# A change to a kernel

A Trainium2 kernel in raw Bass. Each change is traced through the code before it is run; then its result is given, and at the end why.

## The inputs

From the reference program:

~~~python
D_MODEL = 1024
BATCH = 1
SEQ = 512
DEPTH = 2
CHUNK = 64
Q_BLOCK = 128
EPS = 1e-6
NEG_INF = -1e30
MLA_HEADS = 8
QK_NOPE = 64
QK_ROPE = 32
V_HEAD = 64
Q_LORA = 256
KV_LORA = 128
ROPE_THETA = 10000.0
MLA_WIDTH = MLA_HEADS * V_HEAD
POOL_WINDOWS = (2, 4, 8, 16)
POOL_GROUPS = 4
POOL_GROUP_DIM = 64
POOL_WIDTH = POOL_GROUPS * POOL_GROUP_DIM
POOL_MAX_WIN = 16
SGU_BLOCK = 128
SGU_GROUPS = 4
SGU_GROUP_DIM = 64
SGU_WIDTH = SGU_GROUPS * SGU_GROUP_DIM
CONV_K = 3
CONV_WIDTH = 256
N_BRANCH = 4
D_FF = ((8 * D_MODEL + 3 * 256 - 1) // (3 * 256)) * 256
IN_SIZES = (Q_LORA, KV_LORA, QK_ROPE, POOL_WIDTH, SGU_WIDTH, SGU_WIDTH,
            CONV_WIDTH, CONV_WIDTH, CONV_WIDTH, N_BRANCH * D_MODEL)
IN_WIDTH = sum(IN_SIZES)
N_A = DEPTH // 2
N_B = DEPTH - N_A
LEFT_CHUNKS = 8
BAND = (LEFT_CHUNKS + 1) * CHUNK
PAD = LEFT_CHUNKS * CHUNK
D_RNN = D_MODEL
LRU_BLOCKS = 8
LRU_BW = D_RNN // LRU_BLOCKS
CONV_W = 4
LRU_C = 8.0
N_HEADS = 16
HEAD_DIM = D_MODEL // N_HEADS
def setup_inputs(seed=0):
    out = dict(first_inputs(seed))
    for name, value in second_inputs(seed + 1).items():
        if name != "x":
            out[name + "_2"] = value
    return out
def setup_inputs(seed=0):
    import zlib
    import numpy as np
    out = dict(_drawn_inputs(seed))
    spreads = {}
    factors = {'g_cq': 6.738,
     'g_ckv': 4.102,
     'a_norm_2': 4.298,
     'a_conv_b_2': 3.94,
     'a_b_gate_2': 8.0,
     'kv_norm_2': 8.0,
     'k_norm_2': 8.0,
     'b_norm_2': 8.0,
     'b_q_norm_2': 8.0,
     'b_rel_bias_2': 8.0}
    for name, (base, spread) in spreads.items():
        noise = np.random.default_rng([zlib.crc32(name.encode()), seed]).standard_normal(out[name].shape)
        drawn = base * np.exp(spread * noise) if base else spread * noise
        out[name] = __import__('jax').numpy.asarray(drawn.astype(out[name].dtype))
    for name, factor in factors.items():
        out[name] = (out[name] * factor).astype(out[name].dtype)
    return out
~~~

## The kernel

This version passes the check below. Parts that the changes do not touch are left out, as marked.

~~~python
import concourse.bass as bass
from concourse import mybir
from contextlib import ExitStack
F32 = mybir.dt.float32
F32R = mybir.dt.float32r
ALU = mybir.AluOpType
ACT = mybir.ActivationFunctionType
AX = mybir.AxisListType
P = 128
S = 512
# ... lines 11 to 16 stand in the diff
UNIT = 8 * P
WSLOTS = 4
AHEAD = 2
L1 = 2
H1, NOPE, ROPE, VH = 8, 64, 32, 64
QK = NOPE + ROPE
# ... lines 23 to 26 left out
U_LAYER = U_IN + U_SLOTS + U_YA + U_OUT + U_FFN
QK0, UV1 = 14, 16
N_OUT1, N_PART = 2 + 4 + 9 * H1 - 2 + DT, 1 + 3 * H1 - 1 + U_YA
H2, HD2 = 16, 64
QUARTERS = 4
U_AIN, U_AGATE, U_AOUT = 16, 2, DT
U_MLP = QUARTERS * 2 * DT
U_K, U_V, U_Q, U_O = DT, 8, DT, DT
U_SECOND = U_AIN + U_AGATE + U_AOUT + U_MLP + U_K + U_V + U_Q + U_O + U_MLP
NU = L1 * U_LAYER + U_SECOND
# ... lines 37 to 43 left out
VCOL, NV = {}, 0
# ... lines 45 to 47 left out
NORMS = {}
# ... lines 49 to 53 left out
    NORMS[_n] = (len(NORMS), _base, _pbase, _t, _pe)
# ... lines 55 to 58 left out
SPLIT, SRC, _at, _src = {}, {}, 0, 0
# ... lines 60 to 64 left out
    SPLIT[_n], SRC[_n] = _at, _src
    _at += _t
    _src += _t * _v
XDONE = {"post_mix0": 0, "post_ffn0": 8, "post_mix1": 16, "post_ffn1": 24, "a_out": 32, "mlp0": 40, "b_out": 48, "mlp1": 56}
def build(nc, xT, w_all, vecs, cossin, win_fix, pool_w, sgu_wT, sgu_b, sgu_g, bias2, outT):
    base = (nc.sbuf_base + 31) // 32 * 32
    place = [base]
    def at(name, shape, dt, offset):
        return nc.alloc_sbuf_tensor_at(name, shape, dt, offset=offset)
    def room(nbytes):
        o = place[0]
        place[0] += (nbytes + 31) // 32 * 32
        assert place[0] <= nc.sbuf_usable_end, place[0]
        return o
    KB = 1024
    X = at("X", [P, DT, S], F32, room(16 * KB))
    w_hi = at("w_hi", [P, WSLOTS, UNIT], F32R, room(WSLOTS * 4 * KB))
    ow = room(WSLOTS * 4 * KB)
    w_raw = at("w_raw", [P, WSLOTS, UNIT], F32, ow)
    w_lo = at("w_lo", [P, WSLOTS, UNIT], F32R, ow)
# ... lines 85 to 91 stand in the diff
    K1 = at("K1", [P, DT, S], F32, o1 + 16 * KB)
    Mp = at("Mp", [P, DT, S], F32, o1)
    G0 = at("G0", [P, DT, S], F32, o1 + 16 * KB)
    M_hi = at("M_hi", [P, DT, S], F32R, o1)
    M_lo = at("M_lo", [P, DT, S], F32R, o1 + 16 * KB)
# ... lines 97 to 103 left out
    o3 = room(30 * KB)
# ... lines 105 to 111 left out
    probs = at("probs", [P, 1280], F32, o3 + 12 * KB)
# ... lines 113 to 115 left out
    Kh = at("Kh", [P, S], F32, room(2 * KB))
    Dn = at("Dn", [P, DT, S], F32, o3)
    recp = at("recp", [P, DT, 520], F32, o3)
    lru_t = at("lru_t", [P, DT, S], F32, o3)
    lru_u = at("lru_u", [P, S], F32, o3 + 20 * KB)
# ... lines 121 to 128 stand in the diff
    ACC = at("ACC", [P, S], F32, og)
    SQ = at("SQ", [P, 2, S], F32, og + 2 * KB)
    G = at("G", [P, 3, S], F32, og)
    XS = at("XS", [P, 2, S], F32, room(4 * KB))
    V = at("V", [P, NV], F32, room(NV * 4))
    CS = at("CS", [P, S], F32, room(2 * KB))
# ... lines 135 to 142 stand in the diff
    sgub = at("sgub", [P, 2, P], F32, oy + 2 * KB)
# ... lines 144 to 149 stand in the diff
        ps = ctx.enter_context(nc.psum_tensor("ps", [P, 8, S], F32))
        def sem(n):
            return ctx.enter_context(nc.semaphore(n))
        w_loaded = [sem(f"w_loaded{i}") for i in range(WSLOTS)]
        w_hi_ready, w_lo_ready, w_used, unit_out = sem("w_hi_ready"), sem("w_lo_ready"), sem("w_used"), sem("unit_out")
        consts_loaded, consts_made = sem("consts_loaded"), sem("consts_made")
        x_loaded = [sem(f"x_loaded{k}") for k in range(DT)]
        tables_loaded = sem("tables_loaded")
# ... lines 158 to 164 stand in the diff
        hi_ready = sem("hi_ready")
        lo_ready = sem("lo_ready")
        chain = sem("chain")
        a_chain = sem("a_chain")
        part_mm, out_free = sem("part_mm"), sem("out_free")
        br_mm, br_act, br_vec = sem("br_mm"), sem("br_act"), sem("br_vec")
        s_ready, max_ready, exp_done, s_free = sem("s_ready"), sem("max_ready"), sem("exp_done"), sem("s_free")
        p_ready, t_done, pt_a, pt_v, pv_done = sem("p_ready"), sem("t_done"), sem("pt_a"), sem("pt_v"), sem("pv_done")
        sig_done = sem("sig_done")
# ... lines 174 to 180 stand in the diff
            return V[:, VCOL[name] + k:VCOL[name] + k + n]
        def f(ap):
            return ap.bitcast(F32)
# ... lines 184 to 189 stand in the diff
                        ffn=u + U_IN + U_SLOTS + U_YA + U_OUT)
        def a_unit(j):
            return j if j < QK0 else QK0 + 1 if j == 14 else UV1 + 1
# ... lines 193 to 207 left out
        UK = UM0 + U_MLP
        UVV = UK + U_K
        UQ = UVV + U_V
        UO = UQ + U_Q
# ... lines 212 to 232 left out
        def _(eng):
            made = [0]
            def make(ins):
                made[0] += 1
                ins.then_inc(consts_made, 1)
                eng.wait_ge(consts_made, made[0])
            make(eng.memset(ident[:], 0.0))
            make(eng.affine_select(out=ident[:], in_=ident[:], compare_op=ALU.not_equal, fill=1.0, base=0,
                                   pattern=[[-1, P]], channel_multiplier=1))
            make(eng.memset(ones[:], 1.0))
# ... lines 243 to 262 stand in the diff
                if isinstance(u, int) and u >= NU:
                    return
                act.wait_ge(w_loaded[c % WSLOTS], (u - (c % WSLOTS)) * (16 // WSLOTS) + 16)
# ... lines 266 to 272 stand in the diff
                        act.wait_ge(x_loaded[k], 16)
                    else:
                        act.wait_ge(ready[0], ready[1] + k + 1)
                    if on_pe:
                        if k >= 2:
                            act.wait_ge(sq_summed, pb // 8 * 7 + k - 1)
                        nc.scalar.activation(SQ[:, k % 2, :], src(k), ACT.Square).then_inc(sqp_ready, 1)
                    else:
                        if b + k >= 2:
                            act.wait_ge(sq_added, b + k - 1)
                        nc.scalar.activation(SQ[:, (b + k) % 2, :], src(k), ACT.Square).then_inc(sq_ready, 1)
                    if split:
                        nc.scalar.activation(dst(k), src(k), ACT.Copy, scale=v(name, k)).then_inc(hi_ready, 1)
                if meanwhile:
                    meanwhile()
# ... lines 288 to 293 stand in the diff
                for k in range(t):
                    act.wait_ge(src_ready, SRC[name] + k + 1)
# ... lines 296 to 326 stand in the diff
                    act.wait_ge(src_ready, SRC[f"conv{l}"] + k + 1)
                    nc.scalar.activation(Y_hi[:, 8 + k, :], XS[:, k, :], ACT.Copy).then_inc(hi_ready, 1)
            def gate(l, h, b):
                dst = G[:, b - 1, :] if b else G0[:, h, :]
                act.wait_ge(g_lin, l * 4 * DT + 4 * h + (b or 4))
                nc.scalar.activation(dst, dst, ACT.Sigmoid).then_inc(sig_done, 1)
            def slot(l, h):
# ... lines 334 to 340 left out
                off = 0
                for j in range(4):
                    w = P * (j + 1)
                    i = nc.scalar.activation(probs[:, off:off + w], score(j, 0, w), ACT.Exp, bias=st[:, g % 2, j:j + 1],
                                             scale=QK ** -0.5, accum_out=st[:, g % 2, 4 + j:5 + j])
# ... lines 346 to 477 left out
            def mlp(n, U0):
                norm(f"mlp{n}", lambda k: X[:, k, :], (x_done, XDONE["a_out" if n == 0 else "b_out"]), D, True, H_dst)
                def quarter(i):
                    for j in range(8):
                        u = i * 16 + (U0 + j)
                        tick(u, U0 + j)
                        act.wait_ge(w_used, u + 1)
                        nc.scalar.activation(fa[:, j % 2, :], ps[:, (U0 + j) % 4, :], ACT.Relu).then_inc(f_act, 1)
                        act.wait_ge(src_ready, i * 8 + (SRC[f"mlp{n}"] + j + 1))
                        nc.scalar.activation(Y_hi[:, j, :], XS[:, j % 2, :], ACT.Copy).then_inc(hi_ready, 1)
                    for m in range(8):
                        tick(i * 16 + (U0 + 8 + m), U0 + 8 + m)
                with act.Fori(0, QUARTERS - 1) as i:
# ... lines 491 to 518 stand in the diff
        def _(pe):
            MM = nc.tensor.matmul
            def three(out, wh, wl, xh, xl, start, stop):
                MM(out, wh, xh, start=start, stop=False)
                MM(out, wh, xl, start=False, stop=False)
                return MM(out, wl, xh, start=False, stop=stop)
            def unit(u, c, out, xh, xl, tiles, free, ready=None, squares=None, step=1, made=lo_ready):
                pe.wait_ge(w_lo_ready, u + 1)
                if free is not None:
                    pe.wait_ge(unit_out, free)
                s = c % WSLOTS
                for k in range(tiles):
                    if squares:
                        squares(k)
                    if ready is not None:
                        pe.wait_ge(made, ready + (step * (k + 1)))
                    m = three(out, w_hi[:, s, k * P:(k + 1) * P], w_lo[:, s, k * P:(k + 1) * P], xh(k), xl(k), k == 0, k == tiles - 1)
                m.then_inc(w_used, 1)
# ... lines 537 to 542 left out
            def square_sum(name):
                n, b, pb, t, on_pe = NORMS[name]
                def one(k):
                    if k == 0:
                        pe.wait_ge(std_ready, n)
                    pe.wait_ge(sqp_ready, pb + k + 1)
                    MM(ps[:, 7, :], ones[:], SQ[:, k % 2, :], start=k == 0, stop=k == t - 1).then_inc(sq_summed if k < t - 1 else ssum_ready, 1)
                return one
            def norm(name):
                n, b, pb, t, on_pe = NORMS[name]
                if on_pe:
                    for k in range(t):
                        square_sum(name)(k)
                    return
                pe.wait_ge(sq_added, b + t)
                if n:
                    pe.wait_ge(std_ready, n)
# ... lines 560 to 571 stand in the diff
                for i in range(4):
                    n = S - i * P
# ... lines 574 to 609 stand in the diff
            def project(l, u, o):
                pe.wait_ge(w_lo_ready, u + 1)
                s = u % WSLOTS
                for out, c, tiles, free in ((o, 0, (0, 1), o), (o + 1, 2 * P, (2,), o + 1)):
                    if o:
                        freed(l, free)
                    for n, k in enumerate(tiles):
                        c0 = c + n * P
                        m = three(ps[:, bank(out), :], w_hi[:, s, c0:c0 + P], w_lo[:, s, c0:c0 + P], C_hi[:, k, :], C_lo[:, k, :], n == 0, n == len(tiles) - 1)
                    m.then_inc(w_used if c else part_mm, 1)
            def slot(l, h):
                U, O, g = slot_units(l, h), slot_outs(h), l * H1 + h
                s0 = N_OUT1 * l
                if h:
                    pe.wait_ge(out_free, s0 + O["g"][1] - 1)
                    pe.wait_ge(pt_a, g)
                    pe.wait_ge(pt_v, g)
                else:
                    pe.wait_ge(unit_out, first_units(l)["slots"])
                for j in range(4):
                    m = MM(score(j, 0, P * (j + 1)), Qh[:, j * P:(j + 1) * P], Kh[:, 0:P * (j + 1)], start=True, stop=True)
                m.then_inc(s_ready, 1)
                def gate(b):
                    freed(l, O["g"][b])
                    unit(U["g"][b], U["g"][b], ps[:, bank(O["g"][b]), :], Hh, Hl, 8, None)
# ... lines 635 to 641 stand in the diff
                    pe.wait_ge(lo_ready, SPLIT[f"conv{l}"] + 2)
                for y in range(3):
                    freed(l, O["y"][y])
                    for n in range(2):
                        c0 = (2 * y + n) * P
                        m = three(ps[:, bank(O["y"][y]), :], w_hi[:, u % 4, c0:c0 + P], w_lo[:, u % 4, c0:c0 + P],
                                  Y_hi[:, 4 + 2 * y + n, :], Y_lo[:, 4 + 2 * y + n, :], n == 0, n == 1)
                    m.then_inc(w_used if y == 2 else part_mm, 1)
# ... lines 650 to 657 left out
            def attended(l):
                for q in range(U_YA):
                    u = first_units(l)["ya"] + q
                    pe.wait_ge(w_lo_ready, u + 1)
                    for e in range(2):
                        o = YA0 + 2 * q + e
                        freed(l, o)
                        for k in range(4):
                            if q == 0 and e == 0:
                                pe.wait_ge(lo_ready, SPLIT[f"att{l}"] + 2 * (k + 1))
# ... lines 668 to 674 stand in the diff
                unit(w0, w0, ps[:, w0 % 4, :], Hh, Hl, 8, w0 - 3 if l else None, SPLIT[f"pre_mix{l}"], square_sum(f"pre_mix{l}") if l else None)
                if l == 0:
                    norm("pre_mix0")
                gemm(w0 + 1, 4, Hh, Hl)
# ... lines 679 to 742 left out
            for u in (UG, UG + 1):
# ... lines 744 to 749 left out
                for q in range(4):
                    n = 4 * (u - UG) + q
                    pe.wait_ge(lo_ready, SPLIT["rec"] + n + 1)
                    for e in range(2):
                        c0 = (2 * q + e) * P
# ... lines 755 to 760 left out
            def mlp(n, U0):
                norm(f"mlp{n}")
                with pe.Fori(0, QUARTERS) as i:
                    for j in range(8):
                        unit(i * 16 + (U0 + j), U0 + j, ps[:, (U0 + j) % 4, :], Hh, Hl, 8, i * 16 + (U0 + j - 3),
                             None if j else SPLIT[f"mlp_in{n}"])
                    for m in range(8):
# ... lines 768 to 809 stand in the diff
            gemm(UO + 1, DT - 1, Yh, Yl)
            mlp(1, UM1)
        @block.vector
        def _(dve):
            VE = nc.vector
            links = [0]
            def link(ins):
                links[0] += 1
                ins.then_inc(chain, 1)
                dve.wait_ge(chain, links[0])
            def looped(n, per, body):
                base = links[0]
# ... lines 822 to 832 left out
            def add_squares(name, k):
                n, b, pb, t, on_pe = NORMS[name]
                dve.wait_ge(sq_ready, b + k + 1)
                if k == 0:
                    i = VE.tensor_copy(ACC[:], SQ[:, (b + k) % 2, :])
                else:
                    i = VE.tensor_tensor(ACC[:], ACC[:], SQ[:, (b + k) % 2, :], ALU.add)
                i.then_inc(sq_added, 1)
                dve.wait_ge(sq_added, b + k + 1)
# ... lines 842 to 849 left out
            def x_lo(split, gain, k):
                lo_gain(split, k, X[:, k, :], v(gain, k), H_hi[:, k, :], H_lo[:, k, :])
            def norm_x(name, split):
                for k in range(DT):
                    add_squares(name, k)
                    x_lo(split, name, k)
                link(root(name, RS[:]))
# ... lines 857 to 868 left out
            def scaled_out(u, dst):
                dve.wait_ge(w_used, u + 1)
                VE.tensor_tensor(dst, ps[:, u % 4, :], RS[:], ALU.mult).then_inc(unit_out, 1)
                dve.wait_ge(unit_out, u + 1)
            def copy_out(u, dst):
# ... lines 874 to 917 stand in the diff
            def shares(g, pr):
                dve.wait_ge(exp_done, g + 1)
                link(VE.reciprocal(st[:, g % 2, 12:16], st[:, g % 2, 4:8]))
                off = 0
                for j in range(4):
                    w = P * (j + 1)
                    o = pr[:, off:off + w]
                    i = VE.tensor_scalar(o, o, st[:, g % 2, 12 + j:13 + j], None, ALU.mult)
                    if j < 3:
                        link(i)
                    off += w
                i.then_inc(p_ready, 1)
                dve.wait_ge(p_ready, g + 1)
# ... lines 931 to 997 left out
                def low(m):
                    dve.wait_ge(merged_hi, l * DT + m + 1)
                    VE.tensor_tensor(M_lo[:, m, :], XS[:, m % 2, :], f(M_hi[:, m, :]), ALU.subtract).then_inc(merged_lo, 1)
                    dve.wait_ge(merged_lo, l * DT + m + 1)
# ... lines 1002 to 1191 left out
            def mlp(n, U0):
# ... lines 1193 to 1204 left out
                def body(i, lk):
                    ups(i, lk)
                    for m in range(8):
                        c = U0 + 8 + m
                        dve.wait_ge(w_used, i * 16 + (c + 1))
                        VE.tensor_tensor(X[:, m, :], X[:, m, :], ps[:, c % 4, :], ALU.add).then_inc(unit_out, 1)
                        dve.wait_ge(unit_out, i * 16 + (c + 1))
                looped(QUARTERS, 8, body)
# ... lines 1213 to 1241 stand in the diff
def lay_out(inp):
    import numpy as np
    def blocks(w, rows, cols):
# ... lines 1245 to 1249 left out
    def unit(parts):
        u = np.zeros((P, UNIT), np.float32)
        at = 0
        for b in parts:
            u[:, at:at + b.shape[1]] = b
            at += b.shape[1]
        units.append(u)
# ... lines 1257 to 1262 left out
        def head(h):
            c = h * QK + np.r_[0:96, 80:96, 64:80]
            unit(column(inp["w_uq"][l], c, range(2)) + [inp["w_ukv"][l][:, cols(h * P)]])
# ... lines 1266 to 1308 left out
    for half in range(2):
# ... lines 1310 to 1329 left out
    put("k_norm", np.tile(inp["k_norm_2"], 2)), put("q_norm", np.tile(inp["b_q_norm_2"][0], 2))
# ... lines 1331 to 1338 left out
    for half in range(2):
# ... lines 1340 to 1347 left out
    bias2 = inp["b_rel_bias_2"][0][:, np.clip(dist, -63, 128) + 63].transpose(1, 0, 2)
# ... lines 1349 to 1361 left out
~~~

## The check

Each version is built for the chip and then run in the instruction-level simulator with its race detector on. The run must end, and the outputs must be finite and agree with the reference within bounds. A version can fail by a data race, a semaphore race, a deadlock, NaN or inf, wrong values, a read of memory that it has not written, or a refusal by the build. The simulator fills memory that was never written with NaN and refuses most reads of bytes that still belong to an earlier tile. The race detector takes semaphore waits and drains, with what follows from them, as order. Queue order serves between TensorE's matmuls and transposes, except in the row-tile case below; on another engine it does not order a compute instruction's write after an earlier compute instruction's read, whatever the distance. It also counts as data races, when nothing orders them, two engines on one PSUM bank and 32-partition quadrant, reads included; two matmuls from different row tiles of one tiling mode into one bank and quadrant; and two Pool instructions in which different Q7 cores both read or both write the same 16 partitions, the cores being counted from each operand's start partition. A wait on an engine's compute instruction covers its earlier compute instructions. Most reads of SBUF or PSUM bytes last written under another tensor's name are refused, padding included.

## Change 1, to the kernel above

~~~diff
--- before.py
+++ after.py
@@ -11,6 +11,9 @@
 D = 1024
 DT = D // P
 SCORE_AT = ((1, 384), (2, 0), (1, 0), (0, 0))
+PROB_AT = tuple(b * S + c for b, c in SCORE_AT)
+NEAR, PROBS = 2 * P, 2 * P + 3 * 384
+V_BANK = ((4, 5, 0, 1), (2, 3, 6, 7))
 POOL_BANK = (4, 5, 6, 4)
 EPS = 1e-6
 NEG = -1e30
@@ -85,7 +88,8 @@
     oh = room(32 * KB)
     H_hi = at("H_hi", [P, DT, S], F32R, oh)
     H_lo = at("H_lo", [P, DT, S], F32R, oh + 16 * KB)
-    rel_bias = at("rel_bias", [P, H2, 2 * P], F32, oh)
+    probs2 = at("probs2", [P, 3, PROBS], F32, oh)
+    probsT2 = at("probsT2", [P, 2, 1280], F32, oh + 17 * KB)
     o1 = room(32 * KB)
     A = at("A", [P, 16, S], F32, o1)
     Q1 = at("Q1", [P, DT, S], F32, o1)
@@ -121,8 +125,7 @@
     fa = at("fa", [P, 2, S], F32, o3 + 16 * KB)
     fb = at("fb", [P, 2, S], F32, o3 + 20 * KB)
     V2 = at("V2", [P, 4, D], F32, o3)
-    probs2 = at("probs2", [P, 2, 1280], F32, oh + 16 * KB)
-    probsT2 = at("probsT2", [P, 1280], F32, oh + 26 * KB)
+    rel_bias = at("rel_bias", [P, H2, 2 * P], F32, o3 + 16 * KB)
     RS2 = at("RS2", [P, S], F32, room(2 * KB))
     RS = at("RS", [P, S], F32, room(2 * KB))
     og = room(6 * KB)
@@ -135,8 +138,6 @@
     ident = at("ident", [P, P], F32, room(512))
     ones = at("ones", [P, P], F32, room(512))
     ones64 = at("ones64", [P, P], F32, room(512))
-    sel_row = at("sel_row", [1, P], F32, room(512))
-    neg_row = at("neg_row", [1, 64], F32, room(256))
     winfix = at("winfix", [P, 2, 16], F32, room(128))
     poolw = at("poolw", [P, 2, 64], F32, room(512))
     sguw = at("sguw", [P, 4, P], F32, oy)
@@ -144,6 +145,8 @@
     sgug = at("sgug", [P, 256], F32, oy + 3 * KB)
     st = at("st", [P, 2, 16], F32, room(128))
     sp = at("sp", [P, 40], F32, room(160))
+    hn = at("hn", [P, 5, 8], F32, room(160))
+    far = at("far", [P, H2], F32, room(64))
     vnT = at("vnT", [P, 4, 256], F32, o3 + 12 * KB)
     ctx = ExitStack()
     with ctx:
@@ -158,7 +161,7 @@
         layer_loaded = sem("layer_loaded")
         x_done = sem("x_done")
         sqp_ready, sq_summed = sem("sqp_ready"), sem("sq_summed")
-        g_lin, rsT_sum, rsT_std = sem("g_lin"), sem("rsT_sum"), sem("rsT_std")
+        g_lin = sem("g_lin")
         gelu_in, cq_root = sem("gelu_in"), sem("cq_root")
         sq_ready, sq_added, ssum_ready, std_ready = sem("sq_ready"), sem("sq_added"), sem("ssum_ready"), sem("std_ready")
         src_ready = sem("src_ready")
@@ -174,7 +177,10 @@
         merged, merged_hi, merged_lo = sem("merged"), sem("merged_hi"), sem("merged_lo")
         f_lin, f_act = sem("f_lin"), sem("f_act")
         lru_act, lru_vec = sem("lru_act"), sem("lru_vec")
-        hn_sq, hn_mm, hn_std, hn_done = sem("hn_sq"), sem("hn_mm"), sem("hn_std"), sem("hn_done")
+        eps_ready = sem("eps_ready")
+        hn_sq, hn_mm, hn_mean, hn_root, hn_inv, hn_row, hn_turned, hn_done = (
+            sem("hn_sq"), sem("hn_mm"), sem("hn_mean"), sem("hn_root"), sem("hn_inv"), sem("hn_row"), sem("hn_turned"), sem("hn_done"))
+        inv_ready = sem("inv_ready")
         bias_loaded = sem("bias_loaded")
         stored = sem("stored")
         def v(name, k=0, n=1):
@@ -184,6 +190,8 @@
         def score(j, lo, hi):
             bank, c = SCORE_AT[j]
             return ps[:, bank, c + lo:c + hi]
+        def kept(g, j):
+            return probs2[:, g % 3, PROB_AT[j]:PROB_AT[j] + P * (j + 1)]
         def first_units(l):
             u = l * U_LAYER
             return dict(win=u, slots=u + U_IN, ya=u + U_IN + U_SLOTS, out=u + U_IN + U_SLOTS + U_YA,
@@ -243,20 +251,32 @@
             make(eng.memset(ones64[:], 0.0))
             make(eng.memset(ones64[0:64, 0:64], 1.0))
             make(eng.memset(ones64[64:128, 64:128], 1.0))
-            make(eng.memset(sel_row[:], 0.0))
-            make(eng.memset(sel_row[0:1, 0:64], 1.0))
-            make(eng.memset(neg_row[:], NEG))
             for rows, value, lo in ((Qh[96:128, :], 1.0, 0), (Kh[96:128, :], NEG, 64)):
                 make(eng.memset(rows, value))
                 make(eng.affine_select(out=rows, in_=rows, compare_op=ALU.is_ge, fill=0.0, base=-lo,
                                        pattern=[[1, S]], channel_multiplier=-P))
                 make(eng.affine_select(out=rows, in_=rows, compare_op=ALU.is_ge, fill=0.0, base=lo + 63,
                                        pattern=[[-1, S]], channel_multiplier=P))
-            with eng.Fori(0, NU // WSLOTS) as i:
+            def low(u, s):
+                eng.wait_ge(w_hi_ready, u + 1)
+                nc.gpsimd.tensor_tensor(w_lo[:, s, :], w_raw[:, s, :], f(w_hi[:, s, :]),
+                                        ALU.subtract).then_inc(w_lo_ready, 1)
+            with eng.Fori(0, UO // WSLOTS) as i:
                 for s in range(WSLOTS):
-                    eng.wait_ge(w_hi_ready, i * WSLOTS + (s + 1))
-                    nc.gpsimd.tensor_tensor(w_lo[:, s, :], w_raw[:, s, :], f(w_hi[:, s, :]),
-                                            ALU.subtract).then_inc(w_lo_ready, 1)
+                    low(i * WSLOTS + s, s)
+            low(UO, 0)
+            low(UO + 1, 1)
+            for h in range(H2):
+                g = 2 * H1 + h
+                eng.wait_ge(inv_ready, h + 1)
+                for j in range(4):
+                    i = nc.gpsimd.tensor_scalar(kept(g, j), kept(g, j), st[:, g % 2, 12 + j:13 + j], None, ALU.mult)
+                i.then_inc(p_ready, 1)
+                if h in (4, 7):
+                    low(UO + 2 + (h > 4), 2 + (h > 4))
+            with eng.Fori(UO // WSLOTS + 1, NU // WSLOTS) as i:
+                for s in range(WSLOTS):
+                    low(i * WSLOTS + s, s)
         @block.scalar
         def _(act):
             def split_weights(u, c):
@@ -266,7 +286,7 @@
                 nc.scalar.activation(w_hi[:, c % WSLOTS, :], w_raw[:, c % WSLOTS, :], ACT.Copy).then_inc(w_hi_ready, 1)
             def tick(u, c=None):
                 split_weights(u + AHEAD, (u if c is None else c) + AHEAD)
-            def norm(name, src, ready, d, split=None, dst=None, meanwhile=None):
+            def norm(name, src, ready, d, split=None, dst=None, meanwhile=None, by_token=False):
                 n, b, pb, t, on_pe = NORMS[name]
                 for k in range(t):
                     if ready is x_loaded:
@@ -288,6 +308,9 @@
                 act.wait_ge(ssum_ready, n + 1)
                 if not on_pe:
                     act.wait_ge(sq_added, b + t)
+                if by_token:
+                    nc.scalar.activation(st[:, 1, 8:12], ps[:, 7, 0:4], ACT.Sqrt, bias=v("eps"), scale=1.0 / d).then_inc(std_ready, 1)
+                    return
                 nc.scalar.activation(SQ[:, 0 if on_pe else (b + t) % 2, :], ps[:, 7, :], ACT.Sqrt, bias=v("eps"), scale=1.0 / d).then_inc(std_ready, 1)
             H_dst = lambda k: H_hi[:, k, :]
             def split_src(name, t, dst, src):
@@ -296,31 +319,32 @@
                     nc.scalar.activation(dst(k), src(k), ACT.Copy).then_inc(hi_ready, 1)
             def xs(name):
                 return lambda k: XS[:, k % 2, :]
+            def exps(g):
+                act.wait_ge(max_ready, g + 1)
+                for j in range(4):
+                    o = kept(g, j)
+                    i = nc.scalar.activation(o, o, ACT.Exp, bias=st[:, g % 2, j:j + 1], scale=1.0, accum_out=st[:, g % 2, 4 + j:5 + j])
+                i.then_inc(exp_done, 1)
             def attention(g0, heads):
                 def out_hi(g):
                     h = g - g0
                     r = slice(64 * (h % 2), 64 * (h % 2) + 64)
                     act.wait_ge(pv_done, g + 1)
                     nc.scalar.activation(Y_hi[r, h // 2, :], ps[r, 3 + 4 * (h % 2), :], ACT.Copy).then_inc(hi_ready, 1)
-                def exps(g):
-                    act.wait_ge(max_ready, g + 1)
-                    off = 0
-                    for j in range(4):
-                        w = P * (j + 1)
-                        o = probs2[:, g % 2, off:off + w]
-                        i = nc.scalar.activation(o, o, ACT.Exp, bias=st[:, g % 2, j:j + 1], scale=1.0, accum_out=st[:, g % 2, 4 + j:5 + j])
-                        off += w
-                    i.then_inc(exp_done, 1)
-                exps(g0)
                 for g in range(g0, g0 + heads):
+                    h = g - g0
+                    if h in (3, 6):
+                        tick(UO + (h > 3))
                     act.wait_ge(t_done, g + 1)
-                    act.wait_ge(pv_done, g)
-                    nc.scalar.activation(probsT2[:, 0:S], ps[:, 4, :], ACT.Copy)
-                    nc.scalar.activation(probsT2[:, S:S + 384], ps[:, 5, 0:384], ACT.Copy).then_inc(pt_a, 1)
-                    if g > g0:
+                    if h >= 2:
+                        act.wait_ge(pv_done, g - 1)
+                    nc.scalar.activation(probsT2[:, h % 2, 0:S], ps[:, 4, :], ACT.Copy)
+                    nc.scalar.activation(probsT2[:, h % 2, S:S + 384], ps[:, 5, 0:384], ACT.Copy)
+                    nc.scalar.activation(probsT2[:, h % 2, S + 384:1280], ps[:, 6, 0:384], ACT.Copy).then_inc(pt_a, 1)
+                    if h:
                         out_hi(g - 1)
-                    if g + 1 < g0 + heads:
-                        exps(g + 1)
+                    if h + 2 < heads:
+                        exps(g + 2)
                 out_hi(g0 + heads - 1)
             def conv_hi(l):
                 for k in range(2):
@@ -491,28 +515,55 @@
                     quarter(i)
                 quarter(QUARTERS - 1)
             mlp(0, UM0)
-            norm("kv_norm", lambda k: X[:, k, :], (x_done, XDONE["mlp0"]), D, True, H_dst)
-            act.wait_ge(rsT_sum, 1)
-            nc.scalar.activation(st[:, 1, 8:12], ps[:, 7, 0:4], ACT.Sqrt, bias=v("eps"), scale=1.0 / D).then_inc(rsT_std, 1)
-            def head_norms(u0, buf, base):
-                for t in range(8):
-                    tick(u0 + t)
-                    act.wait_ge(unit_out, u0 + t + 1)
-                    nc.scalar.activation(SQ[:, 0, :], buf[:, t, :], ACT.Square).then_inc(hn_sq, 1)
-                    act.wait_ge(hn_mm, base + t + 1)
-                    nc.scalar.activation(SQ[:, 1, :], ps[:, 7, :], ACT.Sqrt, bias=v("eps"), scale=1.0 / HD2).then_inc(hn_std, 1)
-                    act.wait_ge(hn_done, base + t + 1)
-            head_norms(UK, K1, 0)
-            for u in range(UVV, UVV + 8):
+            act.dma_start(rel_bias[:], bias2).then_inc(bias_loaded, 16)
+            norm("kv_norm", lambda k: X[:, k, :], (x_done, XDONE["mlp0"]), D, True, H_dst, by_token=True)
+            def head_raw(i, u, dst, scale):
+                act.wait_ge(w_used, u + 1)
+                if i >= 2:
+                    act.wait_ge(hn_mm, i - 1)
+                nc.scalar.activation(SQ[:, i % 2, :], ps[:, u % 4, :], ACT.Square)
+                nc.scalar.activation(dst, ps[:, u % 4, :], ACT.Copy, scale=scale).then_inc(hn_sq, 1)
+            def head_root(i):
+                act.wait_ge(hn_mean, i + 1)
+                nc.scalar.activation(hn[:, 1, :], hn[:, 0, :], ACT.Ln).then_inc(a_chain, 1)
+                act.wait_ge(a_chain, 5 * L1 + i + 1)
+                nc.scalar.activation(hn[:, 1, :], hn[:, 1, :], ACT.Exp, scale=-0.5).then_inc(hn_root, 1)
+            def head_row(i):
+                act.wait_ge(hn_inv, i + 1)
+                if i:
+                    act.wait_ge(hn_turned, i)
+                nc.scalar.activation(XS[:, 0, :].rearrange("p (n d) -> p n d", d=HD2), hn[:, 3, :, None].to_broadcast([P, 8, HD2]), ACT.Copy).then_inc(hn_row, 1)
+            act.wait_ge(sq_added, NORMS["mlp1"][1])
+            for t in range(8):
+                tick(UK + t)
+                if t:
+                    head_root(t - 1)
+                    head_row(t - 1)
+                head_raw(t, UK + t, K1[:, t, :], 1.0)
+            tick(UVV)
+            head_root(7)
+            head_row(7)
+            for u in range(UVV + 1, UVV + 8):
                 tick(u)
+                if u >= UVV + 5:
+                    for k in range(2 * (u - UVV - 5), 2 * (u - UVV - 5) + 2):
+                        act.wait_ge(w_used, u)
+                        nc.scalar.activation(H_hi[:, k, :], X[:, k, :], ACT.Copy, scale=v("b_norm", k)).then_inc(hi_ready, 1)
             act.wait_ge(w_used, UVV + 8)
-            for k in range(8):
+            for k in (6, 7):
                 nc.scalar.activation(H_hi[:, k, :], X[:, k, :], ACT.Copy, scale=v("b_norm", k)).then_inc(hi_ready, 1)
-            head_norms(UQ, Q1, 8)
-            act.wait_ge(w_used, UQ + 8)
-            act.dma_start(rel_bias[:], bias2).then_inc(bias_loaded, 16)
+            for t in range(8):
+                tick(UQ + t)
+                if t:
+                    head_root(8 + t - 1)
+                    head_row(8 + t - 1)
+                head_raw(8 + t, UQ + t, Q1[:, t, :], HD2 ** -0.5)
+            head_root(15)
+            exps(2 * H1)
+            head_row(15)
+            exps(2 * H1 + 1)
             attention(2 * H1, H2)
-            for u in range(UO, UO + 8):
+            for u in range(UO + 2, UO + 8):
                 tick(u)
             mlp(1, UM1)
         @block.tensor
@@ -560,12 +611,10 @@
                 MM(ps[:, 7, :], ones[:], ACC[:], start=True, stop=True).then_inc(ssum_ready, 1)
             def turn(probs_of, at, done):
                 col = [0, 0, 0, 256]
-                off = 0
                 for j in range(4):
                     for i in range(j + 1):
                         c0 = col[i] + (j - i) * P
-                        m = nc.tensor.transpose(ps[:, at[i], c0:c0 + P], probs_of[:, off + i * P:off + (i + 1) * P], ident[:])
-                    off += (j + 1) * P
+                        m = nc.tensor.transpose(ps[:, at[i], c0:c0 + P], probs_of(j)[:, i * P:(i + 1) * P], ident[:])
                 m.then_inc(done, 1)
             def values(out, Vt, h, prT):
                 o = 0
@@ -574,36 +623,32 @@
                     m = MM(out[:, i * P:S], Vt[:, i, h * 64:(h + 1) * 64], prT[:, o:o + n], start=i == 0, stop=i == 3)
                     o += n
                 m.then_inc(pv_done, 1)
+            def scores(h):
+                g = 2 * H1 + h
+                if h % 2 == 0:
+                    pe.wait_ge(hn_done, 8 + h // 2 + 1)
+                if h:
+                    pe.wait_ge(s_free, h)
+                r = slice(64 * (h % 2), 64 * (h % 2) + 64)
+                for j in range(4):
+                    m = MM(score(j, 0, P * (j + 1)), Q1[r, h // 2, j * P:(j + 1) * P], K1[r, h // 2, 0:P * (j + 1)], start=True, stop=True)
+                m.then_inc(s_ready, 1)
             def attention(g0, heads):
-                def scores(g):
-                    h = g - g0
-                    if g > g0:
-                        pe.wait_ge(s_free, g - g0)
-                    r = slice(64 * (h % 2), 64 * (h % 2) + 64)
-                    for j in range(4):
-                        w = P * (j + 1)
-                        MM(score(j, 0, w), Q1[r, h // 2, j * P:(j + 1) * P], K1[r, h // 2, 0:w], start=True, stop=False)
-                        m = MM(score(j, w - 64, w), sel_row[0:1, :], neg_row[0:1, :], start=False, stop=True)
-                    m.then_inc(s_ready, 1)
-                def turned(g):
-                    pe.wait_ge(p_ready, g + 1)
-                    pe.wait_ge(pt_a, g)
-                    pe.wait_ge(pt_v, g)
-                    turn(probs2[:, g % 2, :], (4, 5, 6, 6), t_done)
                 def valued(g):
                     h = g - g0
                     pe.wait_ge(pt_a, g + 1)
-                    pe.wait_ge(pt_v, g + 1)
                     if h >= 2:
                         pe.wait_ge(lo_ready, SPLIT["att2"] + h - 1)
-                    values(ps[64 * (h % 2):64 * (h % 2) + 64, 3 + 4 * (h % 2), :], V2, h, probsT2)
-                scores(g0)
+                    values(ps[64 * (h % 2):64 * (h % 2) + 64, 3 + 4 * (h % 2), :], V2, h, probsT2[:, h % 2, :])
                 for g in range(g0, g0 + heads):
-                    if g + 1 < g0 + heads:
-                        scores(g + 1)
-                    if g > g0:
+                    h = g - g0
+                    if h + 2 < heads:
+                        scores(h + 2)
+                    pe.wait_ge(p_ready, g + 1)
+                    pe.wait_ge(pt_a, g)
+                    turn(lambda j: kept(g, j), (4, 5, 6, 6), t_done)
+                    if h:
                         valued(g - 1)
-                    turned(g)
                 valued(g0 + heads - 1)
             def freed(l, o):
                 pe.wait_ge(out_free, N_OUT1 * l + o - 3)
@@ -635,7 +680,7 @@
                 for b in (1, 2, 3):
                     gate(b)
                 pe.wait_ge(p_ready, g + 1)
-                turn(probs, (0, 1, 2, 2), t_done)
+                turn(lambda j: probs[:, P * j * (j + 1) // 2:P * (j + 1) * (j + 2) // 2], (0, 1, 2, 2), t_done)
                 u = U["bcd"]
                 pe.wait_ge(w_lo_ready, u + 1)
                 if h == 0:
@@ -668,7 +713,7 @@
                             c0 = (4 * e + k) * P
                             m = three(ps[:, bank(o), :], w_hi[:, u % 4, c0:c0 + P], w_lo[:, u % 4, c0:c0 + P], Y_hi[:, k, :], Y_lo[:, k, :], k == 0, k == 3)
                         m.then_inc(w_used if e else part_mm, 1)
-            pe.wait_ge(consts_made, 15)
+            pe.wait_ge(consts_made, 12)
             for l in range(L1):
                 U = first_units(l)
                 w0 = U["win"]
@@ -768,42 +813,80 @@
                         c = U0 + 8 + m
                         unit(i * 16 + c, c, ps[:, c % 4, :], Yh, Yl, 8, i * 16 + (c - 3), None if m else i * 8 + SPLIT[f"mlp{n}"])
             mlp(0, UM0)
-            norm("kv_norm")
+            def head_sums(i):
+                pe.wait_ge(hn_sq, i + 1)
+                if i:
+                    pe.wait_ge(hn_mean, i)
+                else:
+                    pe.wait_ge(eps_ready, 1)
+                for j in range(4):
+                    m = MM(ps[:, 7, 2 * j:2 * j + 2], SQ[:, i % 2, j * P:(j + 1) * P], ones64[:, 0:P:HD2], start=True, stop=True)
+                m.then_inc(hn_mm, 1)
+            def head_turn(i):
+                pe.wait_ge(hn_row, i + 1)
+                if i:
+                    pe.wait_ge(hn_done, i)
+                for j in range(4):
+                    m = nc.tensor.transpose(ps[:, 6, j * P:(j + 1) * P], XS[:, 0, j * P:(j + 1) * P], ident[:])
+                m.then_inc(hn_turned, 1)
+            def between(i, at=4):
+                def one(k):
+                    if k == at:
+                        if i % 8 >= 2:
+                            head_turn(i - 2)
+                        if i % 8:
+                            head_sums(i - 1)
+                return one
             unit(UK, UK, ps[:, UK % 4, :], Hh, Hl, 8, UK - 3, SPLIT["kv_norm"])
-            pe.wait_ge(std_ready, NORMS["kv_norm"][0] + 1)
+            n, b, pb, t, on_pe = NORMS["kv_norm"]
+            pe.wait_ge(sq_added, b + t)
+            pe.wait_ge(std_ready, n)
             for j in range(4):
                 m = MM(ps[:, 7, j:j + 1], ACC[:, j * P:(j + 1) * P], ones[:, 0:1], start=True, stop=True)
-            m.then_inc(rsT_sum, 1)
-            def head_norm(t):
-                pe.wait_ge(hn_sq, t + 1)
-                if t == 0:
-                    pe.wait_ge(rsT_std, 1)
-                MM(ps[:, 7, :], ones64[:], SQ[:, 0, :], start=True, stop=True).then_inc(hn_mm, 1)
-            for u in range(UK + 1, UK + 8):
-                unit(u, u, ps[:, u % 4, :], Hh, Hl, 8, u - 3)
-                head_norm(u - UK - 1)
-            head_norm(7)
+            m.then_inc(ssum_ready, 1)
+            for t in range(1, 8):
+                if t >= 4:
+                    pe.wait_ge(hn_sq, t - 3)
+                unit(UK + t, UK + t, ps[:, t % 4, :], Hh, Hl, 8, UK + t - 3 if t < 4 else None, squares=between(t))
             for half in range(2):
                 for q in range(4):
                     u = UVV + 4 * half + q
                     pe.wait_ge(w_lo_ready, u + 1)
                     if q == 0:
-                        pe.wait_ge(unit_out, u)
+                        if half == 0:
+                            pe.wait_ge(hn_sq, 6)
+                        else:
+                            pe.wait_ge(hn_done, 8)
                     for k in range(2):
                         wh, wl = w_hi[:, u % 4, k * S:(k + 1) * S], w_lo[:, u % 4, k * S:(k + 1) * S]
+                        if half == 0 and k == 1 and q < 2:
+                            if q == 0:
+                                head_turn(6)
+                                head_sums(7)
+                            else:
+                                head_turn(7)
                         for i in range(4):
                             t = slice(i * P, (i + 1) * P)
                             first, last = q == 0 and k == 0, q == 3 and k == 1
-                            MM(ps[:, i, :], H_hi[:, 2 * q + k, t], wh, start=first, stop=False)
-                            MM(ps[:, i, :], H_hi[:, 2 * q + k, t], wl, start=False, stop=False)
-                            m = MM(ps[:, i, :], H_lo[:, 2 * q + k, t], wh, start=False, stop=last)
+                            o = ps[:, V_BANK[half][i], :]
+                            MM(o, H_hi[:, 2 * q + k, t], wh, start=first, stop=False)
+                            MM(o, H_hi[:, 2 * q + k, t], wl, start=False, stop=False)
+                            m = MM(o, H_lo[:, 2 * q + k, t], wh, start=False, stop=last)
                     m.then_inc(w_used, 1)
-            pe.wait_ge(unit_out, UQ)
-            for u in range(UQ, UQ + 8):
-                unit(u, u, ps[:, u % 4, :], Hh, Hl, 8, u - 3, SPLIT["b_norm"] if u == UQ else None)
-                if u > UQ:
-                    head_norm(8 + u - UQ - 1)
-            head_norm(15)
+            for t in range(8):
+                if t == 0:
+                    pe.wait_ge(unit_out, UVV + 4)
+                elif t == 1:
+                    pe.wait_ge(unit_out, UVV + 8)
+                elif t >= 4:
+                    pe.wait_ge(hn_sq, 8 + t - 3)
+                unit(UQ + t, UQ + t, ps[:, t % 4, :], Hh, Hl, 8, None, SPLIT["b_norm"] if t == 0 else None, squares=between(8 + t))
+            head_turn(14)
+            pe.wait_ge(hn_sq, 15)
+            scores(0)
+            head_sums(15)
+            scores(1)
+            head_turn(15)
             pe.wait_ge(hn_done, 16)
             attention(2 * H1, H2)
             unit(UO, UO, ps[:, UO % 4, :], Yh, Yl, 8, UO - 3, SPLIT["att2"], step=2)
@@ -874,44 +957,41 @@
                 dve.wait_ge(w_used, u + 1)
                 VE.tensor_copy(dst, ps[:, u % 4, :]).then_inc(unit_out, 1)
                 dve.wait_ge(unit_out, u + 1)
-            def attention(g0, heads):
+            def moved(h):
+                g = 2 * H1 + h
+                dve.wait_ge(s_ready, g + 1)
+                if h >= 3:
+                    dve.wait_ge(t_done, g - 2)
+                link(VE.tensor_copy(probs2[:, g % 3, 0:P * 2], score(3, 0, P * 2)))
+                link(VE.tensor_copy(probs2[:, g % 3, S:S + P], score(2, 0, P)))
+                link(VE.scalar_tensor_tensor(kept(g, 0), score(0, 0, P), 1.0, rel_bias[:, h, P:2 * P], ALU.mult, ALU.add))
+                near = ps[:].rearrange("p b s -> p (b s)")[:, NEAR:PROBS].rearrange("p (j c) -> p j c", c=384)[:, :, 0:2 * P]
+                dst = probs2[:, g % 3, NEAR:PROBS].rearrange("p (j c) -> p j c", c=384)[:, :, 0:2 * P]
+                VE.scalar_tensor_tensor(dst, near, 1.0, rel_bias[:, h, None, :].to_broadcast([P, 3, 2 * P]), ALU.mult, ALU.add).then_inc(s_free, 1)
+                dve.wait_ge(s_free, h + 1)
+            def maxima(h):
+                g = 2 * H1 + h
+                for j in range(4):
+                    link(VE.tensor_reduce(st[:, g % 2, 8 + j:9 + j], kept(g, j), AX.X, ALU.max))
+                VE.tensor_scalar(st[:, g % 2, 0:4], st[:, g % 2, 8:12], -1.0, None, ALU.mult).then_inc(max_ready, 1)
+                dve.wait_ge(max_ready, g + 1)
+            def inverse(h):
+                g = 2 * H1 + h
+                dve.wait_ge(exp_done, g + 1)
+                if h >= 2:
+                    dve.wait_ge(p_ready, g - 1)
+                VE.reciprocal(st[:, g % 2, 12:16], st[:, g % 2, 4:8]).then_inc(inv_ready, 1)
+                dve.wait_ge(inv_ready, h + 1)
+            def attention(heads):
                 def out_lo(h):
                     r = slice(64 * (h % 2), 64 * (h % 2) + 64)
                     lo_of("att2", h, Y_lo[r, h // 2, :], ps[r, 3 + 4 * (h % 2), :], Y_hi[r, h // 2, :])
-                def maxima(g):
-                    h = g - g0
-                    dve.wait_ge(s_ready, g + 1)
-                    dve.wait_ge(t_done, g - 1)
-                    off = 0
-                    for j in range(4):
-                        w = P * (j + 1)
-                        far = max(0, w - 2 * P)
-                        near = w - far
-                        link(VE.scalar_tensor_tensor(probs2[:, g % 2, off + far:off + w], score(j, far, w), HD2 ** -0.5,
-                                                     rel_bias[:, h, 2 * P - near:2 * P], ALU.mult, ALU.add))
-                        if far:
-                            i = VE.tensor_scalar(probs2[:, g % 2, off:off + far], score(j, 0, far), HD2 ** -0.5,
-                                                 rel_bias[:, h, 0:1], ALU.mult, ALU.add)
-                            link(i) if j < 3 else i.then_inc(s_free, 1)
-                        off += w
-                    dve.wait_ge(s_free, g - g0 + 1)
-                    off = 0
-                    for j in range(4):
-                        w = P * (j + 1)
-                        link(VE.tensor_reduce(st[:, g % 2, 8 + j:9 + j], probs2[:, g % 2, off:off + w], AX.X, ALU.max))
-                        off += w
-                    VE.tensor_scalar(st[:, g % 2, 0:4], st[:, g % 2, 8:12], -1.0, None, ALU.mult).then_inc(max_ready, 1)
-                    dve.wait_ge(max_ready, g + 1)
-                maxima(g0)
-                for g in range(g0, g0 + heads):
-                    h = g - g0
-                    shares(g, probs2[:, g % 2, :])
+                for h in range(heads):
+                    if h + 2 < heads:
+                        moved(h + 2)
+                        maxima(h + 2)
                     if h + 1 < heads:
-                        maxima(g + 1)
-                    dve.wait_ge(t_done, g + 1)
-                    dve.wait_ge(pv_done, g)
-                    VE.tensor_copy(probsT2[:, S + 384:1280], ps[:, 6, 0:384]).then_inc(pt_v, 1)
-                    dve.wait_ge(pt_v, g + 1)
+                        inverse(h + 1)
                     if h:
                         out_lo(h - 1)
                 out_lo(heads - 1)
@@ -1213,29 +1293,83 @@
                 for k in range(8):
                     dve.sem_inc(x_done, 1)
             mlp(0, UM0)
-            norm_x("kv_norm", "kv_norm")
-            dve.wait_ge(rsT_std, 1)
+            for k in range(DT):
+                add_squares("kv_norm", k)
+                x_lo("kv_norm", "kv_norm", k)
+            dve.wait_ge(std_ready, NORMS["kv_norm"][0] + 1)
+            e2 = hn[:, 4, :].rearrange("p (j n) -> p j n", n=2)
+            for q in range(2):
+                i = VE.tensor_scalar(e2[:, :, q:q + 1], ps[:, 7, 0:4].rearrange("p (j n) -> p j n", n=1), EPS / D, EPS * EPS, ALU.mult, ALU.add)
+                if q == 0:
+                    link(i)
+            i.then_inc(eps_ready, 1)
+            dve.wait_ge(eps_ready, 1)
             link(VE.reciprocal(st[:, 0, 8:12], st[:, 1, 8:12]))
-            def head_norms(u0, buf, base, gain):
-                for t in range(8):
-                    scaled_out(u0 + t, buf[:, t, :])
-                    dve.wait_ge(hn_std, base + t + 1)
-                    link(VE.reciprocal(XS[:, 0, :], SQ[:, 1, :]))
-                    VE.scalar_tensor_tensor(buf[:, t, :], buf[:, t, :], v(gain), XS[:, 0, :], ALU.mult, ALU.mult).then_inc(hn_done, 1)
-                    dve.wait_ge(hn_done, base + t + 1)
-            head_norms(UK, K1, 0, "k_norm")
-            for half in range(2):
+            def head_mean(i):
+                dve.wait_ge(hn_mm, i + 1)
+                VE.scalar_tensor_tensor(hn[:, 0, :], ps[:, 7, 0:8], 1.0 / HD2, hn[:, 4, :], ALU.mult, ALU.add).then_inc(hn_mean, 1)
+                dve.wait_ge(hn_mean, i + 1)
+            def head_inverse(i):
+                dve.wait_ge(hn_root, i + 1)
+                link(VE.tensor_tensor(hn[:, 2, :], hn[:, 1, :], hn[:, 1, :], ALU.mult))
+                link(VE.tensor_tensor(hn[:, 2, :], hn[:, 2, :], hn[:, 0, :], ALU.mult))
+                link(VE.tensor_scalar(hn[:, 2, :], hn[:, 2, :], -0.5, 1.5, ALU.mult, ALU.add))
+                if i:
+                    dve.wait_ge(hn_row, i)
+                VE.tensor_tensor(hn[:, 3, :], hn[:, 1, :], hn[:, 2, :], ALU.mult).then_inc(hn_inv, 1)
+                dve.wait_ge(hn_inv, i + 1)
+            def head_scaled(i, dst, gain):
+                dve.wait_ge(hn_turned, i + 1)
+                VE.scalar_tensor_tensor(dst, dst, v(gain), ps[:, 6, :], ALU.mult, ALU.mult).then_inc(hn_done, 1)
+                dve.wait_ge(hn_done, i + 1)
+                dve.sem_inc(unit_out, 1)
+            def head(i):
+                if i >= 8:
+                    head_scaled(i, Q1[:, i - 8, :], "q_norm")
+                else:
+                    head_scaled(i, K1[:, i, :], "k_norm")
+            for t in range(1, 8):
+                if t >= 2:
+                    head(t - 2)
+                head_mean(t - 1)
+                head_inverse(t - 1)
+            head(6)
+            head_mean(7)
+            head_inverse(7)
+            head(7)
+            dve.wait_ge(bias_loaded, 16)
+            link(VE.tensor_copy(far[:].rearrange("p (h n) -> p h n", n=1), rel_bias[:, :, 0:1]))
+            for q in range(4):
+                hs = slice(4 * q, 4 * q + 4)
+                link(VE.tensor_tensor(rel_bias[:, hs, :], rel_bias[:, hs, :], far[:, hs, None].to_broadcast([P, 4, 2 * P]), ALU.subtract))
+            link(VE.memset(rel_bias[0:64, :, 192:256], NEG))
+            def v_out(half):
                 for q in range(3):
                     dve.sem_inc(unit_out, 1)
-                dve.wait_ge(w_used, UVV + 4 * half + 4)
                 for i_ in range(4):
-                    link(VE.tensor_scalar(V2[:, i_, half * S:(half + 1) * S], ps[:, i_, :], st[:, 0, 8 + i_:9 + i_], None, ALU.mult))
+                    link(VE.tensor_scalar(V2[:, i_, half * S:(half + 1) * S], ps[:, V_BANK[half][i_], :], st[:, 0, 8 + i_:9 + i_], None, ALU.mult))
                 dve.sem_inc(unit_out, 1)
+            dve.wait_ge(w_used, UVV + 4)
+            v_out(0)
             for k in range(8):
                 x_lo("b_norm", "b_norm", k)
-            head_norms(UQ, Q1, 8, "q_norm")
-            dve.wait_ge(bias_loaded, 16)
-            attention(2 * H1, H2)
+            dve.wait_ge(w_used, UVV + 8)
+            v_out(1)
+            for t in range(1, 8):
+                if t >= 2:
+                    head(8 + t - 2)
+                head_mean(8 + t - 1)
+                head_inverse(8 + t - 1)
+            head(14)
+            moved(0)
+            head_mean(15)
+            maxima(0)
+            head_inverse(15)
+            moved(1)
+            maxima(1)
+            inverse(0)
+            head(15)
+            attention(H2)
             for k in range(8):
                 add_to_x(UO + k, k, "b_out")
             mlp(1, UM1)
~~~

### Trace

1. Hunks in order.
   - Constants: `PROB_AT` = (896, 1024, 512, 0), `NEAR`=256, `PROBS`=1408, `V_BANK`.
   - SBUF: `probs2` [P,3,1408] at oh, `probsT2` [P,2,1280] at oh+17 KB, `rel_bias` at o3+16 KB; `sel_row`/`neg_row` go, `hn`/`far` come.
   - Semaphores: `hn_*`, `eps_ready`, `inv_ready` added; `rsT_*`, `hn_std` gone.
   - Pool: three memsets fewer, softmax scaling, split `low` loops.
   - ACT: token root, `head_raw/root/row`, early bias DMA, exps two heads ahead.
   - PE: `scores`, `turn` by lambda, `head_sums`, `head_turn`, V banks, waits.
   - DVE: `moved`, `maxima`, `inverse`, `head_*`, bias preparation.

2. Layout. `probs2` takes 3*1408*4 = 16896 B; `probsT2` starts at 17408 and ends at 27648, inside 32 KB. The slots j3 0..512, j2 512..896, j0 896..1024 and j1 1024..1280 tile 0..1280. `moved` writes 0..256, 512..640, 896..1024, then near blocks 256..512, 640..896 and 1024..1280. Every byte that `kept` reads is written under the name `probs2`. Small rooms shrink by 768 B and grow by 224 B.

3. Does `rel_bias` cut into live data? It spans o3+16..32 KB, over `fa`, `fb` and, beyond the 30 KB room, `Qh`. `Qh` is first-layer data. The DMA follows ACT's `mlp(0)`, whose final `act.wait_ge(src_ready, ...)` follows DVE's use of `fa`. The DVE lines using `fb` are left out; the visible ACT wait covers DVE work up to that product. `V2` ends at o3+16 KB. `bias_loaded` closes DVE's reads.

4. Constants: memsets of `sel_row` (2) and `neg_row` (1) leave 15-3 = 12, matching `consts_made, 12`.

5. Arithmetic. Raw projections lack the token factor, so eps must be divided by its square: `EPS / D` times the sum plus `EPS * EPS` does that. `ones64[:, 0:P:HD2]` picks columns 0 and 64, one per head half; output column 2j+n matches `hn`. `head_root` gives exp(-0.5 ln m), then the DVE Newton step y(1.5-0.5my²). `XS` index j*128+n*64+d transposes into bank 6 as head dimension by token. Q alone carries 1/8 through Copy, while its square uses unscaled PSUM. Correct.

6. Bias: subtracting `far` per row shifts each softmax row evenly, so unbiased far columns agree. `memset(rel_bias[0:64, :, 192:256], NEG)` masks the last 64 columns for rows 0..63, as the removed selector matmul did. Each DVE instruction has at most one PSUM tensor, as the Trainium skill's PSUM page requires.

7. K rounds. t=1: PE at k=4 runs `head_sums(0)` after `hn_sq`≥1 and `eps_ready`. DVE means and inverts; ACT writes the row. t=2: PE turns 0 after `hn_row`≥1 and sums 1. t=7: turns 5, sums 6. The remainder runs in V: q=0 turns 6 and sums 7, q=1 turns 7. ACT's `head_row(6)` precedes `head_raw(7)`, and `tick(UVV)` precedes `head_root(7)`, so weights keep coming. No cycle appears.

8. Buffers of that chain. `SQ[i%2]` is rewritten after `hn_mm`≥i-1, which covers i-2. `hn[:,3]` waits on `hn_row`≥i, and XS on `hn_turned`≥i. `hn[:,0]` is rewritten after `hn_root` of the previous head. `hn[:,1]` is rewritten after `hn_mean`, behind the previous DVE inverse. Within `head_root` the read-after-write uses `a_chain` at 5*L1+i+1 = 11+i. The earlier increments that make 10 are in left-out lines, so that base cannot be checked.

9. PSUM banks. K t≥4 waits `hn_sq, t-3`: unit t-4 has been read. V half 0 uses 4,5,0,1 after `hn_sq`≥6, freeing units 4 and 5. Half 1 uses 2,3,6,7 after `hn_done`≥8, freeing units 6,7 and banks 6,7. Q t=0 waits UVV+4, t=1 waits UVV+8. With eight head increments, `unit_out` reaches UVV; the two `v_out` calls add 4 each. Eight Q heads then reach UO. Bank 7's eps reads finish before `eps_ready`.

10. H rewritten during V half 1? ACT at u=UVV+5 waits `w_used, UVV+5` and writes k=0,1, which q=0 has finished reading. The next pairs wait UVV+6 and UVV+7, and the last UVV+8. DVE's low part follows the high part. Safe.

11. Hand-over to attention. PE: turn 14, `hn_sq`≥15, scores 0, sums 15, scores 1, turn 15. `hn_sq`≥15 frees banks 0..2; unit 7 sits in bank 3. DVE: head 14, moved 0, mean 15, maxima 0, inverse 15, moved 1, maxima 1, inverse 0, head 15. ACT: root 15, exps 16, row 15, exps 17. Each wait meets an increment earlier in the other queues. `moved(0)` overwrites H only after `s_ready`≥17, behind the last Q unit. Scores 0 and 1 use different row tiles in the same banks; `s_free`≥1 orders them.

12. Attention trips. h=0: PE scores 2 (`s_free`≥2), then `p_ready`≥17 and turn. ACT copies, then exps(18). h=1: moved(3) waits `t_done`≥17, freeing slot 19%3 = 16%3; valued(16) waits `pt_a`≥17. h=5: moved(7), g=23, waits `t_done`≥21; ACT's copy of g=21 waits `pv_done`≥20, covering g=19. h=15: no further scores; turn, valued 14, valued 15. The last out reads bank 7, rows 64..127. Could `st` be overwritten early? `maxima(h+2)` follows `inverse(h)`, whose `exp_done` wait covers ACT; `inverse(h)` waits `p_ready`≥g-1 before reusing columns 12..15.

13. Pool. Its in-place SBUF `tensor_scalar` takes a [P,1] scalar; all four start at partition 0 and touch disjoint columns. `inv_ready` orders them after Exp. Could the weight work block? ACT's tick at h=3 supplies UO+2 before Pool's h=4 wait; the tick at h=6 supplies UO+3 before h=7. Loops cover 0..UO-1, UO, UO+1, UO+2, UO+3, then the rest. `p_ready` increments by Pool start at 17, behind DVE's sixteen through `inv_ready`.

14. Tail. ACT resumes ticks at UO+2, already having done UO and UO+1. `unit(UO)` waits `att2` low parts, and PE's earlier `p_ready` and `lo_ready` waits in attention put it behind bank 0's last read. `mlp(1)` writes `fa` after all `rel_bias` reads.

15. Weighing: no printed fault remains. The riskiest new access is `moved(0)` over H data, closed by `dve.wait_ge(s_ready, g + 1)`; after it, slot reuse is closed by `dve.wait_ge(t_done, g - 2)`. The residual doubt is the unseen `a_chain` base. The forecast is a pass.

Verdict before the run: it passes the check (chance of passing: 82 in 100).

### Result

The version passed the check. It also gave the right result on a Trainium2 chip.

## Why change 1 passed

A near version failed with a data race:

~~~text
PsumBankConflict: PSUM bank conflict (core 0): Activation READ(ps) and the earlier DVE READ(ps) both use PSUM bank 7, partitions 0-31, and nothing orders them: the earlier instruction is DVE instruction #1278 and engine Activation is only synchronized with DVE instructions through #1277.
[cut]
~~~

From that version to this one:

~~~diff
--- before.py
+++ after.py
@@ -820,5 +820,4 @@
                 else:
                     pe.wait_ge(eps_ready, 1)
-                    pe.wait_ge(std_ready, NORMS["kv_norm"][0] + 1)
                 for j in range(4):
                     m = MM(ps[:, 7, 2 * j:2 * j + 2], SQ[:, i % 2, j * P:(j + 1) * P], ones64[:, 0:P:HD2], start=True, stop=True)
@@ -834,5 +833,5 @@
                 def one(k):
                     if k == at:
-                        if i >= 2 and i % 8 != 1:
+                        if i % 8 >= 2:
                             head_turn(i - 2)
                         if i % 8:
@@ -1298,5 +1297,5 @@
                 add_squares("kv_norm", k)
                 x_lo("kv_norm", "kv_norm", k)
-            dve.wait_ge(ssum_ready, NORMS["kv_norm"][0] + 1)
+            dve.wait_ge(std_ready, NORMS["kv_norm"][0] + 1)
             e2 = hn[:, 4, :].rearrange("p (j n) -> p j n", n=2)
             for q in range(2):
@@ -1306,5 +1305,4 @@
             i.then_inc(eps_ready, 1)
             dve.wait_ge(eps_ready, 1)
-            dve.wait_ge(std_ready, NORMS["kv_norm"][0] + 1)
             link(VE.reciprocal(st[:, 0, 8:12], st[:, 1, 8:12]))
             def head_mean(i):
~~~

The weakest place is bank 7 after PE's token sums. Two engines read the same four columns: ACT's by-token root `ps[:, 7, 0:4]` with `ACT.Sqrt`, and DVE's two `tensor_scalar` reads that build `e2`. ACT starts after `ssum_ready`. In this version DVE first executes `dve.wait_ge(std_ready, NORMS["kv_norm"][0] + 1)`, and that count is raised by the ACT root itself, so the reads run one after the other. PE's next write to bank 7, `head_sums(0)`, waits for `eps_ready`, which follows both reads.

The near version had DVE wait only for `ssum_ready`, with the `std_ready` wait placed after the `e2` reads. Both readers then depended on PE, and neither on the other's read. The message reports this: an Activation read and a DVE read of `ps`, bank 7, partitions 0-31, with Activation synchronized only through #1277 and not with #1278. That #1278 is one of the `e2` reads is likely, since the message names no line.

The deciding rule is the check's own: two engines on one bank and quadrant, reads included. The Trainium skill's PSUM page reports the same collision as measured for a ScalarE read against a VectorE read. The near version's run on a chip: not run.

The trace in hindsight. The forecast was right. Step 9 came nearest to the deciding place, with "Bank 7's eps reads finish before `eps_ready`". That is true, but it never sets ACT's root read against DVE's `e2` reads or quotes the `std_ready` wait that separates them, so the riskiest pair stayed unexamined. Step 15 named `moved(0)` over H data as the main risk instead. Steps 3 and 8 touched left-out lines, the uses of `fb` and the base of `a_chain`. The pass shows that the check found no fault at either.

To carry over. When a change lets a second engine read a PSUM bank that another engine reads after the same matmul, look for a wait between the two readers, since a shared wait on the matmul orders neither against the other.
